# A change to a kernel

A Trainium2 kernel in Tile. Each change is traced through the code before it is run; then its result is given, and at the end why.

## The inputs

From the reference program:

~~~python
D_MODEL = 2048
BATCH = 1
SEQ = 512
DEPTH = 1
N_MIXERS = 4
PLE_DIM = 256
EPS = 1e-6
BLOCK = 128
SWA_HEADS = 32
SWA_KV_HEADS = 4
SWA_HEAD_DIM = 64
SWA_GROUP = SWA_HEADS // SWA_KV_HEADS
SWA_WIDTH = SWA_HEADS * SWA_HEAD_DIM
SWA_KV_WIDTH = SWA_KV_HEADS * SWA_HEAD_DIM
WINDOW = 128
REL_BUCKETS = 32
REL_MAX_DIST = 128
CONV_WIDTH = D_MODEL
CONV_TAPS = 3
SSM_WIDTH = D_MODEL
SSM_GROUP = 16
SSM_STATE = 64
SSM_GROUPS = SSM_WIDTH // SSM_GROUP
DT_MIN = 1e-3
DT_MAX = 1e-1
FOX_HEADS = 32
FOX_HEAD_DIM = 64
FOX_WIDTH = FOX_HEADS * FOX_HEAD_DIM
kernel_name = 'hybrid_swa_conv_s5_fox_trunk'
~~~

The reference program's inputs, by name, type and shape:

~~~text
x: float32 [1, 512, 2048]
p: float32 [1, 1, 512, 256]
norm_g: float32 [1, 2048]
final_g: float32 [2048]
rel_bias: float32 [32, 32]
swa_w_in: float32 [1, 2048, 4608]
swa_w_out: float32 [1, 2048, 2048]
swa_sinks: float32 [1, 32]
conv_w_in: float32 [0, 2048, 8192]
conv_kernel: float32 [0, 3, 2048]
conv_w_out: float32 [0, 2048, 2048]
ssm_w_in: float32 [0, 2048, 4096]
ssm_lam_re: float32 [0, 128, 64]
ssm_lam_im: float32 [0, 128, 64]
ssm_log_dt: float32 [0, 128]
ssm_b_re: float32 [0, 128, 64, 16]
ssm_b_im: float32 [0, 128, 64, 16]
ssm_c_re: float32 [0, 128, 16, 64]
ssm_c_im: float32 [0, 128, 16, 64]
ssm_d: float32 [0, 2048]
ssm_w_glu: float32 [0, 2048, 4096]
ssm_b_glu: float32 [0, 4096]
ssm_w_out: float32 [0, 2048, 2048]
fox_w_in: float32 [0, 2048, 8192]
fox_w_fg: float32 [0, 2048, 32]
fox_b_fg: float32 [0, 32]
fox_w_out: float32 [0, 2048, 2048]
ple_proj: float32 [1, 256, 2048]
ple_norm: float32 [1, 2048]
ple_gate: float32 [1, 2048, 2048]
~~~

## The kernel

This version passes the check below. Parts that the changes do not touch are left out, as marked.

~~~python
from contextlib import ExitStack
from functools import partial as partial_of
import numpy as np
import concourse.bass as bass
import concourse.tile as tile
from concourse import mybir
from concourse._compat import with_exitstack
F32 = mybir.dt.float32
F32R = mybir.dt.float32r
AF = mybir.ActivationFunctionType
ALU = mybir.AluOpType
AX = mybir.AxisListType
PSUM = bass.MemoryType.PSUM
D = 2048
S = 512
P = 128
KC = D // P
NB = S // P
HEADS = 32
KVH = 4
HD = 64
PAIRS = HEADS // 2
TWOS = PAIRS // 2
HB = P // 2
UNITS = S // HB
QB = P // 4
KEYS = P + QB
BUCKETS = 32
MAX_DIST = 128
WINDOW = 128
PLE = 256
EPS = 1e-6
MASKED = -3.0e38
TOEP = 384
WARM = 24
XW = S + 1 + 768
def bucket_of(dist):
    exact = BUCKETS // 2
    d = np.maximum(dist, 1).astype(np.float32)
    large = exact + (
        np.log(d / exact) / np.log(MAX_DIST / exact) * (BUCKETS - exact)
    ).astype(np.int32)
    large = np.minimum(large, BUCKETS - 1)
    return np.where(dist < exact, dist, large).astype(np.int32)
@with_exitstack
def trunk_kernel(ctx: ExitStack, tc: tile.TileContext, a: dict):
    nc = tc.nc
    def pool(name, bufs=1, **kw):
        return ctx.enter_context(tc.tile_pool(name=name, bufs=bufs, **kw))
    ctx.enter_context(tc.manual_schedule(engines={mybir.EngineType.PE, mybir.EngineType.SP}))
    const = pool("const")
    psum = pool("psum", bufs=2, space=PSUM)
    banks_s = ExitStack()
    others = {"s": banks_s.enter_context(tc.tile_pool(name="psum_s", bufs=2, space=PSUM))}
    pn = const.tile([P, KC], F32, name="pn")
    whole = pool("whole", bufs=4)
    wpool = pool("wpool", bufs=3)
    acts = pool("acts", bufs=KC // 2)
    mid = ExitStack()
    more = mid.enter_context(tc.tile_pool(name="more", bufs=KC // 2))
    def quarter(name):
        return whole.tile([P, 4, S], F32, tag="quarter", name=name)
    def bank(name, tag):
        return others.get(tag, psum).tile([P, 512], F32, tag=tag, name=name)
    WE = 1024
    class Weights:
        def __init__(self, ahead):
            self.srcs, self.ahead, self.raw, self.made = [], ahead, [], []
            self.todo, self.asked, self.apart = [], 0, False
        def add(self, src):
            self.srcs.append(src)
        def load(self, upto):
            for i in range(len(self.raw), upto):
                self.raw.append(wpool.tile([P, WE], F32, tag="wraw", name=f"wraw{i}"))
                nc.sync.dma_start(self.raw[i], self.srcs[i])
        def _make(self, i):
            self.load(min(i + 2, len(self.srcs)))
            raw = self.raw[i]
            hi = wpool.tile([P, WE], F32R, tag="whi", name=f"whi{i}")
            lo = wpool.tile([P, WE], F32R, tag="wlo", name=f"wlo{i}")
            nc.scalar.copy(hi, raw)
            nc.vector.tensor_sub(lo, raw, hi.bitcast(F32))
            self.made.append(tuple(t.rearrange("p (k c) -> p k c", k=8) for t in (hi, lo)))
        def get(self, i):
            while self.asked <= min(i + self.ahead, len(self.srcs) - 1):
                self.todo.append(partial_of(self._make, self.asked))
                self.asked += 1
            while self.todo and not (self.apart and i < len(self.made)):
                self.todo.pop(0)()
            return self.made[i]
    W = Weights(ahead=2)
    def mm3(ps, sh, sl, mh, ml, first, last, more=False):
        nc.tensor.matmul(ps, sh, mh, start=first, stop=False, skip_group_check=more)
        nc.tensor.matmul(ps, sh, ml, start=False, stop=False, skip_group_check=more)
        nc.tensor.matmul(ps, sl, mh, start=False, stop=last, skip_group_check=more)
    sinkb = const.tile([P, TWOS], F32, name="sinkb")
    warm = const.tile([P, 1], F32, tag="one", name="warm")
    nc.vector.memset(warm, 1.0)
    nc.scalar.activation(warm, warm, AF.Sqrt)
    ones = nc.const_aps.tensor(1.0, [P, P], mybir.dt.bfloat16)
    warm_ps = bank("warm_ps", "o")
    for _ in range(WARM):
        nc.tensor.matmul(warm_ps[:, :P], ones, ones, start=True, stop=True)
    xh, xl = [], []
    q_ps = {t: bank(f"qps{t}", "p") for t in range(2)}
    blank = quarter("blank")[:, 0, : P // 2]
    nc.vector.memset(blank, 0.0)
    zeros = blank.bitcast(mybir.dt.bfloat16)
    row_of_ones = nc.const_aps.tensor(1.0, [P, S], mybir.dt.bfloat16)
    for t in range(2):
        nc.tensor.matmul(q_ps[t], zeros, row_of_ones, start=True, stop=False, skip_group_check=True)
    kt_ps = [bank(f"ktps{t}", "s") for t in range(2)]
    v_ps = [bank(f"vps{t}", "ttoo"[t]) for t in range(NB)]
    rstd1 = const.tile([P, NB], F32, name="rstd1")
    ssq1 = const.tile([P, NB], F32, tag="sums", name="ssq1")
    def run(gen):
        for _ in gen:
            pass
    def rsqrt_mean(out, ssq, n, nm):
        w = out.shape[-1]
        of = nm if w == 1 else "r"
        ms, rt, y, t = (
            const.tile([P, 1 if w == 1 else NB], F32, tag=f"{v}_{of}", name=f"{v}_{nm}")[:, :w]
# ... lines 124 to 141 left out
    for kind, c in kinds:
        for n in range(2):
            W.add(a["w_gate_in" if kind == "g" else "w_q"][c][:, n * WE : (n + 1) * WE])
    kvq = mid.enter_context(tc.tile_pool(name="kvq", bufs=1))
    rb = kvq.tile([P, S], F32, name="rb")
    pre = ExitStack()
    start_pool = pre.enter_context(tc.tile_pool(name="start", bufs=3))
    front = ExitStack()
    for k in range(KC):
# ... lines 151 to 156 left out
        both = start_pool.tile([P, 2 * 768], F32R, tag="w0s", name=f"w0s{k}")
        high_at, low_at = {512: 0, 0: 256, 256: 512}, {256: 768, 0: 1024, 512: 1280}
        def part_of(at, c, n=256):
            return both[:, at[c] : at[c] + n]
        def two_of(at):
            return both[:, min(at[0], at[256]) : max(at[0], at[256]) + 256].rearrange("p (n c) -> p n c", n=2)
        half = S // 2
        xw = start_pool.tile([P, XW], F32, tag="xw", name=f"xw{k}")
        parts = {0: (0, 2 * half + 1, XW), 1: (0, 3 * half + 1, XW)}.get(k, (0, XW))
        for c0, c1 in zip(parts, parts[1:]):
            nc.sync.dma_start(xw[:, c0:c1], a["first"][k][:, c0:c1])
        xr = xw[:, : 2 * (2 * half + 1)].rearrange("p (n c) -> p n c", n=2)[:, :, :half]
        g1 = xw[:, half : half + 1]
        w_at = {512: half + 1, 0: 3 * half + 1, 256: 4 * half + 1}
        room = acts if k < KC // 2 else more
        h = room.tile([P, S], F32R, tag="ah", name=f"xh{k}")
        l = room.tile([P, S], F32R, tag="al", name=f"xl{k}")
        h2, l2 = (v.rearrange("p (n c) -> p n c", n=2) for v in (h, l))
        def high(n=slice(0, 2)):
            nc.scalar.mul(h2[:, n], xr[:, n], g1)
        def low(n=slice(0, 2)):
            nc.vector.scalar_tensor_tensor(
                out=l2[:, n], in0=xr[:, n], scalar=g1, in1=h2[:, n].bitcast(F32), op0=ALU.mult, op1=ALU.subtract
            )
        def weights(c, n, cast):
            src = xw[:, w_at[c] : w_at[c] + n]
            to, rest = part_of(high_at, c, n), part_of(low_at, c) if n == 256 else two_of(low_at)[:, ::-1]
            cast(to, src)
            if n > 256:
                src, to = src.rearrange("p (n c) -> p n c", n=2), two_of(high_at)
            nc.vector.tensor_sub(rest, src, to.bitcast(F32))
        if k == 0:
            first, second = slice(0, 1), slice(1, 2)
# ... lines 190 to 224 left out
        for t in range(2):
            mm3(kt_ps[t], kh[t], kl[t], h, l, f, e)
        for part in "hl" if f else "lh":
            for t in range(NB):
                c = slice(t * P, (t + 1) * P)
                if part == "h":
                    nc.tensor.matmul(v_ps[t], h[:, c], part_of(high_at, 256, 512), start=f, stop=e, skip_group_check=True)
                else:
# ... lines 233 to 235 left out
        if 3 <= k < 3 + NB:
            t = k - 3
            xn = quarter(f"xn{t}").rearrange("p k t -> p (k t)")
            nc.sync.dma_start(xn, a["x"][t * P : (t + 1) * P, :])
            nc.scalar.activation(xn, xn, AF.Square, accum_out=ssq1[:, t : t + 1])
        if k == 9:
            run(rsqrt_mean(rstd1, ssq1, D, "r1"))
            rdram = tc.dram_tile([NB, P], F32, name="rdram")
            nc.gpsimd.dma_start(rdram.rearrange("t p -> p t"), rstd1)
            nc.gpsimd.dma_start(rb, rdram.rearrange("t p -> (t p)").partition_broadcast(P))
        if k == 10:
            for h in range(4):
                nc.sync.dma_start(sinkb[QB * h : QB * h + QB], a["sinks"][h].partition_broadcast(QB))
            nc.sync.dma_start(pn, a["ple_norm"])
    W.load(3)
    W.get(0)
    Q = {}
    def evac_q(c, ps, to=None):
        to = ps if to is None else to
        d, u = divmod(c, 2)
        if u == 0:
            Q[d] = kvq.tile([P, S // QB, 4, QB], F32R, tag="q", name=f"q{d}", bufs=2)
        halves = slice(0, 64), slice(64, 128)
        def scaled():
            nc.vector.scalar_tensor_tensor(out=to, in0=ps, scalar=HD ** -0.5, in1=rb, op0=ALU.mult, op1=ALU.mult)
        def split(low):
            for e in range(2):
                src = to[halves[e]].rearrange("p (s q) -> p s q", q=QB)
                hi, lo = Q[d][halves[e], :, 2 * u + e], Q[d][halves[1 - e], :, 2 * u + e]
                if low:
                    nc.vector.tensor_sub(lo, src, hi.bitcast(F32))
                else:
                    nc.scalar.copy(hi, src)
        return scaled, partial_of(split, False), partial_of(split, True)
    during = ExitStack()
# ... lines 271 to 276 left out
    first_q = [evac_q(c, q_ps[c], misc[:, 3 * c]) for c in range(2)]
    for part in (first_q[0][0], first_q[1][0], *first_q[0][1:], *first_q[1][1:]):
        part()
    both_kt = kvq.tile([P, 2, S], F32, name="kt")
    kt = [both_kt[:, t] for t in range(2)]
    K = {}
    def make_key(h):
        t, e = divmod(h, 2)
        k = K[h] = kvq.tile([P, S // QB, 2, QB], F32R, tag="k", name=f"k{h}", bufs=2)
        same = slice(64 * e, 64 * e + 64)
        def part(low):
            src = kt[t][same].rearrange("p (j k) -> p j k", k=QB)
            for o in (slice(0, 64), slice(64, 128)):
                if low:
                    nc.vector.tensor_sub(k[o, :, 1], src, k[same, :, 0].bitcast(F32))
                else:
                    nc.scalar.copy(k[o, :, 0], src)
        return partial_of(part, False), partial_of(part, True)
    heads = lambda v: v.rearrange("p (h d) -> p h d", h=KVH)
    V = [kvq.tile([P, KVH, 2, HD], F32R, name=f"V{t}") for t in range(NB)]
    def split(dst, v):
        return (
            lambda: nc.scalar.copy(dst[:, :, 0, :], heads(v)),
            lambda: nc.vector.tensor_sub(dst[:, :, 1, :], heads(v), dst[:, :, 0, :].bitcast(F32)),
        )
    nc.vector.tensor_mul(kt[0], kt_ps[0], rb)
    for part in make_key(0):
        part()
    nc.vector.tensor_mul(kt[1], kt_ps[1], rb)
    full = quarter("values").rearrange("p k (t c) -> p (k t) c", t=2)
    values = [full[:, t] for t in range(NB)]
    for t in range(NB):
# ... lines 309 to 311 left out
        )
    for part in split(V[0], values[0]):
        part()
    relb, tvec = misc[:HEADS, 1, :BUCKETS], misc[:HEADS, 2, :TOEP]
    nc.gpsimd.dma_start(relb, a["rel"])
    nc.gpsimd.memset(tvec, MASKED)
    exact = BUCKETS // 2
    bk = bucket_of(np.arange(WINDOW))
    nc.gpsimd.tensor_copy(tvec[:, P - 1 : P - 1 + exact], relb[:, :exact])
    for b in range(exact, BUCKETS):
        d = np.nonzero(bk == b)[0]
        if len(d):
            lo, n = P - 1 + int(d.min()), len(d)
            nc.gpsimd.tensor_copy(tvec[:, lo : lo + n], relb[:, b : b + 1].to_broadcast([HEADS, n]))
    tdram = tc.dram_tile([HEADS, TOEP], F32, name="tdram")
    nc.gpsimd.dma_start(tdram, tvec)
    pre.close()
    banks_s.close()
    spsum = mid.enter_context(tc.tile_pool(name="psum_w", bufs=1, space=PSUM))
    operands = mid.enter_context(tc.tile_pool(name="operands", bufs=1, reuse_waits="tile"))
    apool = mid.enter_context(tc.tile_pool(name="attn", bufs=1, reuse_waits="tile"))
    U, T, PT, O, gates, biases = {}, {}, {}, {}, {}, {}
    DV = operands.tile([P, NB - 1, 2, KVH * 2 * HD], F32R, name="DV")
    twice = operands.tile([P, KVH * 2 * HD], F32R, name="twice")
    def spread_first():
        src = V[0][:HB].rearrange("p h l d -> p (h l d)").bitcast(F32)
        for o in range(2):
            nc.sync.dma_start(twice[HB * o : HB * o + HB].bitcast(F32), src)
    diffs = {}
    def make_diff(n):
        if n == 1:
            diffs["all"] = quarter("diffs").rearrange("p k t -> p (k t)")
        w = KVH * HD
        v = values[0] if n == 3 else diffs["all"][:, 3 * S + (n - 1) * w : 3 * S + n * w]
        lower, upper = slice(0, HB), slice(HB, P)
        nc.gpsimd.tensor_sub(v[lower], values[n][lower], values[n - 1][lower])
        nc.gpsimd.tensor_sub(v[upper], values[n - 1][upper], values[n][upper])
        dst = diffs["all"][:, (n - 1) * S : n * S].bitcast(F32R)
        diffs[n] = split(dst.rearrange("p (h l d) -> p h l d", h=KVH, l=2), v)
    def spread_diff(n):
        src = diffs["all"][:, (n - 1) * S : n * S]
        for b in range(2):
            for o in range(2):
                nc.sync.dma_start(DV[HB * o : HB * o + HB, n - 1, b].bitcast(F32), src[HB * b : HB * b + HB])
    def first_chores(i, step):
        if step == 0 and i < NB - 1:
            make_diff(i + 1)
        if step == 0 and i == 1:
            spread_first()
        if step and 1 <= i < NB:
            diffs[i][step - 1]()
        if step == 2 and 1 <= i - 1 < NB:
            spread_diff(i - 1)
        if step and 1 <= i - 2 < NB:
            split(V[i - 2], values[i - 2])[step - 1]()
    def load_bias(d):
        biases[d] = apool.tile([P, KEYS], F32, tag="bias", name=f"bias{d}", bufs=2)
        for h in range(4):
            src = bass.AP(
                tensor=tdram.tensor, offset=tdram.offset + (4 * d + h) * TOEP + P - QB, ap=[[1, QB], [1, KEYS]]
            )
            nc.sync.dma_start(biases[d][QB * h : QB * h + QB], src)
    def scores(i):
        d, g = divmod(i, UNITS)
        if g == 4 and d + 1 < TWOS:
            load_bias(d + 1)
        of_keys = K[d // 2].rearrange("p j l k -> p (j l k)")
        s_ps = spsum.tile([P, 2, S], F32, tag="w", name=f"s{i}")
        number = [min(2 * g + u + 1, 5) * QB for u in range(2)]
        for u in range(2):
            first, n = max(2 * g + u - 4, 0), number[u]
            st = Q[d][:, 2 * g + u].rearrange("p h q -> p (h q)")
            nc.tensor.matmul(s_ps[:, u, : 2 * n], st, of_keys[:, first * 2 * QB : (first * QB + n) * 2], start=True, stop=True)
        W = KEYS + 2
        t = apool.tile([P, 2, W], F32, tag="t", name=f"t{i}", bufs=3)
        at = t[:, 0, 0:1]
        def two(of, stride, n):
            return bass.AP(tensor=at.tensor, offset=at.offset + of, ap=[at.ap[0], [stride, 2], [1, n]])
        def by_block(out, u, n):
            of = s_ps[:, u, : 2 * n].rearrange("p (j l k) -> p l j k", l=2, k=QB)
            return out.rearrange("p (j k) -> p j k", k=QB), of[:, 0], of[:, 1]
        late = QB if g >= 2 else 0
        seen = [t[:, 0, 0 : P + 1], t[:, 1, 1 + late : P + 2 + late] if late else t[:, 1, 0 : P + 1]]
        near = P if g else HB
# ... lines 396 to 398 left out
        pr = [t[:, u, 1 + late * u : 1 + late * u + near] for u in range(2)]
        nc.gpsimd.tensor_copy(two(0, W + W - 1 if late else W, 1), sinkb[:, d : d + 1].unsqueeze(1).to_broadcast([P, 2, 1]))
        for u, n in enumerate(number):
            if n < near:
                nc.gpsimd.memset(t[:, u, 1 + n : 1 + near], MASKED)
        yield
        bias = biases[d][:, ::-1]
        if g < 2:
            for u, n in enumerate(number):
                blocks_of, high, low = by_block(t[:, u, 1 : 1 + n], u, n)
                nc.vector.tensor_add(blocks_of, high, bias[:, KEYS - n :].rearrange("p (j k) -> p j k", k=QB))
            for u, n in enumerate(number):
                blocks_of, high, low = by_block(t[:, u, 1 : 1 + n], u, n)
                nc.vector.tensor_add(blocks_of, low, blocks_of)
        else:
            x = t[:, :, 1 : 1 + KEYS].rearrange("p u (j k) -> p u j k", k=QB)
            of = s_ps[:, :, : 2 * KEYS].rearrange("p u (j l k) -> p u l j k", l=2, k=QB)
            spread = bias.rearrange("p (j k) -> p j k", k=QB).unsqueeze(1).to_broadcast([P, 2, KEYS // QB, QB])
            nc.vector.tensor_add(x, of[:, :, 0], spread)
            nc.vector.tensor_add(x, of[:, :, 1], x)
            nc.vector.tensor_max(two(1, W + P, QB), t[:, :, 1 : 1 + QB], t[:, :, 1 + P : 1 + KEYS])
        sm = apool.tile([P, 24], F32, tag="sm", name=f"sm{i}", bufs=4)
        nc.vector.tensor_reduce(sm[:, 0:2], both, axis=AX.X, op=ALU.max, negate=True)
        yield
        for u in range(2):
            su = seen[u]
            nc.scalar.activation(su, su, AF.Exp, bias=sm[:, u : u + 1], accum_out=sm[:, 2 + u : 3 + u])
        yield
        nc.vector.reciprocal(sm[:, 4:6], sm[:, 2:4])
        yield
        for u in range(2):
            nc.scalar.mul(pr[u], pr[u], sm[:, 4 + u : 5 + u])
        yield
        a, v = divmod(i, 2)
        if not v:
            T[a] = operands.tile([P, 512], F32, tag="turned", name=f"turned{a}", bufs=2)
        to = T[a].rearrange("p (j v u q) -> p v u j q", j=4, v=2, u=2)[:, v]
        for u in range(2):
            out, src = to[:, u], pr[u].rearrange("p (j q) -> p j q", q=QB)
            if g == 0:
                out = to[:, 1, 2 * u : 2 * u + 2]
            if late and (g + u) % 2:
                out, src = (w.rearrange("p (x y) q -> p x y q", x=2) for w in (out, src))
                out = out[:, ::-1]
            nc.vector.transpose(out, src)
    apart_of, back = {}, {}
    def within(v, a):
        return v[:, :, QB if a % (UNITS // 2) == 0 else 0 :]
    def send(a):
        apart_of[a] = tc.dram_tile([P, 512], F32, name=f"turned_of{a}")
        nc.scalar.dma_start(*(within(v.rearrange("p (j x) -> p j x", j=4), a) for v in (apart_of[a], T.pop(a))))
    def fetch(a):
        back[a] = operands.tile([P, 512], F32, tag="back", name=f"back{a}", bufs=2)
        src = apart_of.pop(a).rearrange("(h k) (j x) -> j k h x", h=4, j=4)
        for j in range(4):
            to = back[a][QB * j : QB * j + QB].rearrange("p (h x) -> p h x", h=4)
            nc.sync.dma_start(within(to, a), within(src[j], a))
    def turn(i):
        g = i % UNITS
        a, v = divmod(i, 2)
        src = back[a].rearrange("p (h v x) -> p v h x", h=4, v=2)[:, v]
        r = operands.tile([P, 2, 256], F32R, tag="r", name=f"r{i}", bufs=2)
        if g == 0:
            rh, rl = (r[:, l].rearrange("p (h u q) -> p u h q", h=4, u=2) for l in range(2))
            src = src[:, :, QB:]
            lower, upper = slice(0, HB), slice(HB, P)
            nc.scalar.copy(rh[lower, 0], src[lower])
            nc.scalar.copy(rl[upper, 1], src[upper])
            nc.vector.tensor_sub(rh[upper, 0], src[lower], rh[lower, 0].bitcast(F32))
            nc.vector.tensor_sub(rh[upper, 1], src[upper], rl[upper, 1].bitcast(F32))
            nc.scalar.copy(rh[lower, 1], rl[upper, 1].bitcast(F32))
        else:
            rh, rl = (r[:, l].rearrange("p (h x) -> p h x", h=4) for l in range(2))
            nc.scalar.copy(rh, src)
            nc.vector.tensor_sub(rl, src, rh.bitcast(F32))
        yield
        own = None
        if g >= 2:
            own = operands.tile([P, 2, 256], F32R, tag="own", name=f"own{i}", bufs=2)
            rows = slice(0, P) if g % 2 else slice(0, HB)
            flat = lambda v: v[rows].rearrange("p l (u q) -> p (l u) q", q=HB)
            sign = -1 if g % 2 else 1
            nc.gpsimd.affine_select(
                out=flat(own), in_=flat(r).bitcast(F32), pattern=[[0, 8], [sign, HB]], compare_op=ALU.is_ge, fill=0.0,
                base=-HB - 1 if g % 2 else 0, channel_multiplier=-sign,
            )
        PT[i] = (r, own)
        yield
        if own is not None:
            here, there = slice(HB, P), slice(0, HB)
            if g % 2 == 0:
                here, there = there, here
            nc.scalar.copy(own[there, 0], own[here, 1].bitcast(F32))
    def weigh(i):
        d, g = divmod(i, UNITS)
        n, b = divmod(g, 2)
        kv = d // 2
        r, own = PT.pop(i)
        if g == 0:
            U[d] = both_kt if d == 6 else apool.tile([P, 2, S], F32, tag="u", name=f"u{d}", bufs=2)
# ... lines 499 to 505 left out
        for low in range(2 if g else 0):
            nc.tensor.matmul(out, first, r[:, low], start=low == 0, stop=own is None and low == 1)
        if own is not None:
            nc.tensor.matmul(
# ... lines 510 to 512 left out
        if b:
            dst = U[d][:, :, n * P : (n + 1) * P].rearrange("p u (b q) -> p b u q", b=2)
            lower, upper = slice(0, 64), slice(64, 128)
            tmp = apool.tile([P, 2, 2, HB], F32, tag="tmp", name=f"tmp_{i}", bufs=1)
            for e, (o, x) in enumerate(((lower, upper), (upper, lower))):
                nc.scalar.copy(tmp[o], ops[x, :, :, e, :])
            for e, o in enumerate((lower, upper)):
                nc.vector.tensor_add(dst[o], ops[o, :, :, e, :], tmp[o])
        if g == UNITS - 1:
            for c in (2 * d, 2 * d + 1):
                weighed.add(c)
# ... lines 524 to 527 left out
    def gate_value(c):
        src = gates[c // 4][:, c % 4, :]
        nc.vector.scalar_tensor_tensor(
            out=src, in0=src, scalar=0.5, in1=U[c // 2][:, c % 2], op0=ALU.mult, op1=ALU.mult
        )
    def open_gate(c, ps):
        x = gates[c // 4][:, c % 4, :]
        def opened():
            nc.vector.scalar_tensor_tensor(out=x, in0=ps, scalar=1.0, in1=x, op0=ALU.add, op1=ALU.mult)
            open_gates.add(c)
            if c in weighed:
                idle.append(partial_of(gate_value, c))
        return (
            lambda: nc.vector.tensor_mul(x, ps, rb),
            lambda: nc.scalar.activation(ps, x, AF.Tanh, scale=0.5),
            opened,
        )
    def blk(t):
        return slice(t * P, (t + 1) * P)
    rooms = []
    ORDER_OUT, ORDER_PLE = (1, 7, 6, 5, 3, 2, 4), (1, 7, 2, 6, 5, 3, 4)
    summed, copies, adds = {}, [], []
    def block(nm, r, c, jj, m):
        r = r if nm == "w_out" else 3 - r
        return a[nm][2 * (c - 1) + jj, 4 * (r - 1) + m]
    SUMS = [("w_out", 7), ("w_out", 5), ("w_out", 6), ("w_out", 4), ("ple_gate", 7), ("ple_gate", 5)]
    BASE = {7: (1, 2), 5: (1, 1), 6: 7, 4: 6}
    MORE = {7: (2, 2), 5: (1, 2), 6: (1, 1), 4: (2, 1)}
    for nm, p in SUMS:
        for jj in range(2):
            for m in range(4):
                t = summed[nm, p, jj, m] = tc.dram_tile([P, WE], F32, name=f"{nm}_{p}_{jj}_{m}")
                copies.append((t, block(nm, *BASE[p], jj, m) if p in (7, 5) else summed[nm, BASE[p], jj, m]))
                adds.append((t, block(nm, *MORE[p], jj, m)))
    for m in range(4):
        summed["ple_gate", 6, 1, m] = tc.dram_tile([P, WE], F32, name=f"ple_gate_6_1_{m}")
    SUM_STEPS = 2 * len(copies) + 6
    SUMS_EARLY = 16
    def sum_weights(i):
        if i % 2 == 0 and i // 2 < len(copies):
            nc.sync.dma_start(*copies[i // 2])
        elif i % 2 == 1 and 0 <= i // 2 - 3 < len(adds):
            nc.gpsimd.dma_start(*adds[i // 2 - 3], accum_op=ALU.add, max_dma_last_dim=8192)
    class Pieces:
        def __init__(self):
            self.specs, self.base, self.made, self.grown, self.due = [], {}, {}, {}, []
        def add(self, kind, srcs, key=None):
            self.specs.append((kind, srcs, key))
        def _prepare(self, i):
            kind, src, key = self.specs[i]
            if kind in ("grow", "again"):
                t = self.grown[key]
                if kind == "grow":
                    nc.gpsimd.dma_start(t, src, accum_op=ALU.add)
                else:
                    nc.gpsimd.dma_start(t, src)
            else:
                if kind == "seed":
                    t = self.grown[key] = rooms[0].tile([P, WE], F32, tag="grown", name=f"grown{i}", bufs=8)
                else:
                    self.raws += 1
                    if far_from <= i < far_to:
                        t = rooms[0].tile([P, WE], F32, tag="grown", name=f"braw{i}", bufs=8)
                    elif rooms and i >= far_to and self.raws % 4 == 0:
                        t = rooms[0].tile([P, WE], F32, tag="fourth", name=f"braw{i}")
                    else:
                        t = wpool.tile([P, WE], F32, tag="wraw", name=f"braw{i}")
                nc.sync.dma_start(t, src)
            self.base[i] = t
        def _split(self, i):
            raw = self.base.pop(i)
            hi = wpool.tile([P, WE], F32R, tag="whi", name=f"bhi{i}")
            lo = wpool.tile([P, WE], F32R, tag="wlo", name=f"blo{i}")
            n = raw.shape[-1]
            nc.scalar.copy(hi[:, :n], raw)
            nc.vector.tensor_sub(lo[:, :n], raw, hi[:, :n].bitcast(F32))
            self.made[i] = tuple([t[:, :512], t[:, 512:]] for t in (hi, lo))
        def split_last(self, k, hi, lo):
            i = len(self.specs) - 8 + k
            raw = self.base.pop(i)
            nc.scalar.copy(hi, raw)
            nc.vector.tensor_sub(lo, raw, hi.bitcast(F32))
            self.made[i] = tuple([t[:, :512], t[:, 512:]] for t in (hi, lo))
        done = raws = 0
        def ahead(self, i):
            last = len(self.specs) - 9
            for n in range(max(i, 0), min(i + 6, last) + 1):
                kind = self.specs[n][0]
                if n not in self.base and n >= self.done and kind not in ("grow", "again", "emb") and (kind == "seed" or n <= i + (5 if far_from <= n < far_to else 4 if i >= far_to else 3)):
                    self._prepare(n)
            first = at_ple[ORDER_PLE[0], 0][0] - 4
            if first <= i < first + 4 and seeds[i - first] not in self.base:
                self._prepare(seeds[i - first])
            while self.done <= min(i + 2, last):
                self._split(self.done)
                self.done += 1
        def get(self, i):
            self.ahead(i)
            key = self.specs[i][2]
            if key is not None:
                n = next((n for n in range(i + 1, len(self.specs)) if self.specs[n][2] == key), None)
                if n is not None:
                    self.due.append((i + (2 if self.specs[i][0] == "seed" else 3), n))
                    self.due.sort()
            while self.due and self.due[0][0] <= i:
                self._prepare(self.due.pop(0)[1])
            return self.made.pop(i)
    B = Pieces()
    def add_stage(nm, order):
        at = {}
        for p in order:
            for jj in range(2):
                at[p, jj] = []
                for m in range(4):
# ... lines 642 to 647 left out
                    kind = "one" if p not in growing else "seed" if p == growing[0] else "grow"
                    if kind == "grow" and (nm, p, jj, m) in summed:
                        kind = "again"
                    B.add(kind, src, (nm, jj, m) if p in growing else None)
                    if nm == "w_out" and (p, jj, m) in EMBED_AT:
                        at.setdefault("embed", []).append(len(B.specs))
                        B.add("emb", None)
        return at
    EMBEDS = {
        (6, 1): [(1, 1)], (5, 0): [(5, 0)], (5, 1): [(5, 1)], (3, 0): [(3, 0)], (3, 1): [(3, 1)],
    }
    EMBED_AT = [
# ... lines 660 to 665 left out
    class Forms:
        def __init__(self, quarters, nm):
            self.q, self.nm, self.made = quarters, nm, {}
        def steps(self, p):
            self.made[p] = []
            for h in range(2):
# ... lines 672 to 681 left out
                for n in range(2):
                    v = src[:, 2 * n : 2 * n + 2]
                    fh = acts.tile([P, 2, 256], F32R, tag="ah", name=f"fh{self.nm}{p}_{h}{n}")
                    fl = acts.tile([P, 2, 256], F32R, tag="al", name=f"fl{self.nm}{p}_{h}{n}")
# ... lines 686 to 697 left out
    def projections():
        parts = {}
        for m, (kind, c) in enumerate(kinds):
            while any(v in chores for v in parts.get(m - 2, ())):
                chores.pop(0)()
            ps = bank(f"{kind}ps{c}", "p")
            for k in range(KC):
                if m == len(kinds) - 1 and k % 8 == 0:
                    B.ahead(k // 8 - 2)
                if m == len(kinds) - 1 and 2 <= k:
                    next(first_form, None)
                wh, wl = W.get(2 * m + k // 8)
                mm3(ps, wh[:, k % 8, :], wl[:, k % 8, :], xh[k], xl[k], k == 0, k == KC - 1)
                if k == KC - 1:
                    if kind == "g" and c % 4 == 0:
                        gates[c // 4] = quarter(f"gate{c // 4}")
                    parts[m] = (evac_q if kind == "q" else open_gate)(c, ps)
                    chores.extend(parts[m])
                yield
    proj = projections()
    load_bias(0)
    W.apart = True
    for n in range(KC):
        next(proj)
        if n % 4 == 3 and W.todo:
            W.todo.pop(0)()
    blocks = TWOS * UNITS
    def sums_in(i):
        if i == 0:
            return range(0, SUMS_EARLY, 2)
        if i < 4:
            return range(4 * i + 3, min(4 * i + 7, SUMS_EARLY), 2)
        n, of = SUM_STEPS - SUMS_EARLY, blocks
        return range(SUMS_EARLY + (i - 4) * n // of, SUMS_EARLY + (i - 3) * n // of)
    left = KC * (len(kinds) - 1)
    def some(of, n=1):
        for _ in range(min(n, len(of))):
            of.pop(0)()
    softmax = iter(())
    total = left
    turned = iter(())
    for i in range(blocks + 9):
        before, softmax = softmax, scores(i) if i < blocks else iter(())
        value = weigh(i - 9) if 9 <= i else iter(())
        next(value, None)
        next(softmax, None)
        next(turned, None)
        next(before, None)
        next(softmax, None)
        first_chores(i, 0)
        if i in (6, 20, 36):
            idle.extend(make_key(1 + i // 16))
        share = total * (i + 1) // (blocks + 8) - total * i // (blocks + 8) if i < blocks + 8 else 0
        left -= share
        for n in range(max(share, 6)):
            if n < share:
                next(proj)
            if n == 4 and i % 2 == 0 and 2 <= i <= blocks + 0:
                send((i - 2) // 2)
            if n == 2 and i % 2 == 0 and 4 <= i <= blocks + 2:
                fetch((i - 4) // 2)
            if n == 2:
                next(turned, None)
            if n == 1:
                next(before, None)
            if n == 2:
                next(value, None)
            if n == 0:
                some(W.todo)
            if n in (0, 4):
                first_chores(i, 1 + n // 4)
                some(chores or idle)
            if n == 2 and len(chores) > 1:
                some(chores)
            if n == 3:
                next(softmax, None)
            if n == 5:
                next(softmax, None)
            if n == 2:
                turned = turn(i - 7) if 7 <= i < blocks + 7 else iter(())
                next(turned, None)
        if i < blocks + 4:
            for n in sums_in(i):
                sum_weights(n)
    for _ in proj:
        pass
    while chores or idle:
        some(chores or idle)
    during.close()
    mid.close()
    others["s"] = pool("psum_s2", space=PSUM, bufs=2, reuse_waits="tile")
    late = pool("late", reuse_waits="tile")
    rooms.append(late)
    x1s = late.tile([P, 4, NB, 512], F32, name="x1s")
    x1 = [x1s[:, j] for j in range(4)]
    ssq2 = const.tile([P, NB, 4], F32, name="ssq2")
    ssq3 = const.tile([P, NB, 5], F32, name="ssq3")
    chain = {}
    def banks(p, jj, nm):
        if p in (6, 5, 3):
            return chain[jj]
        tag = "sp"[jj] if p not in (7, 2) else "to"[jj]
        ps = [bank(f"{nm}{p}_{jj}_{tb}", tag) for tb in range(2)]
        if p == 1:
            chain[jj] = ps
        return ps
    later = []
    def some_later(parts):
        for _ in range(-(-len(later) // parts)):
            later.pop(0)()
    def unit(p, jj, at, forms, todo, between=lambda m, ps: None):
        ps = banks(p, jj, forms.nm)
        f = forms.made[p]
        first = p not in (6, 5, 3)
        for m in range(4):
            bh, bl = B.get(at[p, jj][m])
            for kk in range(2):
                k = 2 * m + kk
                fh, fl = f[m]
                for tb in range(2):
                    mm3(ps[tb], fh[:, kk, blk(tb)], fl[:, kk, blk(tb)], bh[kk], bl[kk], first and k == 0, k == 7, not first)
            some_later(4 - m)
            todo()
            between(m, ps)
        return ps
    def load_x(j, queue):
        queue.dma_start(x1[j], a["x"].rearrange("(t p) d -> p t d", p=P)[:, :, j * 512 : (j + 1) * 512])
    def partial(nm):
        return late.tile([P, 2, 2, 512], F32, tag="partial", name=nm, bufs=3)
# ... lines 827 to 830 left out
    ROOT_AT = (6, 0, 2), (6, 1, 0)
    def squares(t, j):
        nc.scalar.activation(s2[:, 1, t % 2], x1[j][:, t, :], AF.Square, accum_out=ssq2[:, t, j : j + 1])
    hT, swapped = {}, {}
    SQ = P // 4
    apart, gathered = {}, {}
    def turn_blocks(j, th):
# ... lines 838 to 840 left out
        else:
            t = late.tile([P, WE], F32, tag="e", name=f"blocks{j}_{th}", bufs=2)
        to = t.rearrange("p (a k t q) -> p t k a q", a=4, k=4, t=2)
        for tb in range(2):
            assert not missing[j, 2 * th + tb]
            src = x1[j][:, 2 * th + tb, :].rearrange("p (k a q) -> p k a q", k=4, a=4)
            nc.vector.transpose(to[:, tb], src)
        apart[j, th] = tc.dram_tile([P, WE], F32, name=f"apart{j}_{th}")
        nc.gpsimd.dma_start(apart[j, th], t)
    def gather_blocks(j, th):
        src = apart[j, th].rearrange("(b i) (a x) -> a i b x", b=4, a=4)
        room = s1[:, j % 2] if not th else s7[:, 0 if j == 1 else j % 2] if j != 0 else s2[:, 0]
        to = gathered[j, th] = room.rearrange("p n c -> p (n c)")
        for quad in range(4):
            nc.gpsimd.dma_start(to[SQ * quad : SQ * quad + SQ].rearrange("p (b x) -> p b x", b=4), src[quad])
    def scale_turned(j, th):
        if j not in hT:
            hT[j] = swapped[(j + 2) % 4] = quarter(f"hT{j}")
        src = gathered[j, th].rearrange("p (b k t q) -> p k b t q", b=4, k=4, t=2)
        for n in range(4):
            to = hT[j][:, n, th * 256 : th * 256 + 256].rearrange("p (t b q) -> p b t q", t=2, b=4)
            nc.scalar.mul(to, src[:, n], pn[:, 4 * j + n : 4 * j + n + 1])
    turns_at = {
        (2, 0, 0): [(turn_blocks, 2, 0)], (2, 0, 1): [(turn_blocks, 3, 0)],
# ... lines 865 to 874 left out
    def turns_due(at):
        for part, j, th in turns_at.get(at, ()):
            part(j, th)
    ple_forms = Forms(swapped, "g")
    ple_first = ple_forms.steps(1)
    missing = {(j, t): {(0, 0): 2, (1, 0): 3, (0, 1): 1, (1, 1): 2}[t // 2, j // 2] for j in range(4) for t in range(NB)}
    def add_to_x(j, t, sign, ps):
        xt = x1[j][:, t, :]
        if sign > 0:
            nc.vector.tensor_add(xt, ps, xt)
        else:
            nc.vector.tensor_sub(xt, xt, ps)
        missing[j, t] -= 1
        if not missing[j, t]:
            if j >= 2 and t >= 2:
                squares(t, j)
            else:
                squares_due.append(partial_of(squares, t, j))
    embeds = {
        (c, jj): tc.dram_tile([P, 2, 512], F32, name=f"embeds{c}_{jj}") for c in (1, 5, 3, 4) for jj in range(2)
    }
    class Embedding:
        def __init__(self, at):
            self.at, self.done = at, 0
            flat = lambda v: v.rearrange("p a b c -> p (a b c)")
            v1, v7 = flat(s1), flat(s7)
            self.b1, self.b4, self.b5 = v7[:, :512], v7[:, 512:WE], v7[:, WE:]
            self.b2, self.b3 = v1[:, :WE], v1[:, WE:]
            self.p = s2[:, 0]
            self.forms, self.X, self.temp = {}, {}, {}
            self.next = 0
        def src(self, r, c, jj):
            return a["ple_proj"][(r - 1) * P : r * P, (2 * (c - 1) + jj) * 512 : (2 * (c - 1) + jj + 1) * 512]
        def left(self):
            self.left_of = late.tile([P, 2, 512], F32, tag="spare", name="left_of")
        def prepare(self, step):
            b1, b4, b5 = self.b1, self.b4, self.b5
            (b20, b21), (b30, b31) = ((v[:, :512], v[:, 512:]) for v in (self.b2, self.b3))
            b50, b51 = b5[:, :512], b5[:, 512:]
            load = nc.sync.dma_start
            add = partial_of(nc.gpsimd.dma_start, accum_op=ALU.add)
            src = self.src
            if step == "p":
# ... lines 918 to 946 left out
        def make_forms(self):
            r = self.p
            high, low = (late.tile([P, WE], F32R, tag="e", name=f"p_{v}", bufs=2) for v in ("high", "low"))
            rest = late.tile([P, D], F32R, tag="fg", name="p_rest")
            (a11, a21), (a12, a22) = ((r[:, k, :256], r[:, k, 256:]) for k in range(2))
            at = {
                1: (rest[:, WE : WE + 256], rest[:, WE + 256 : WE + 512]),
                24: (high[:, :512], low[:, :512]), 75: (high[:, 512:], low[:, 512:]), 63: (rest[:, :512], rest[:, 512:WE]),
            }
            self.forms[1] = at[1]
# ... lines 957 to 959 left out
            def split(q, v):
                fh, fl = at[q]
                nc.scalar.copy(fh, v)
                nc.vector.tensor_sub(fl, v, fh.bitcast(F32))
# ... lines 964 to 975 left out
        def times(self, q, piece, half, banks, first=False):
            fh, fl = self.forms[q]
            (bh, bl) = (v[half] for v in piece)
            for tb in range(2):
                mm3(banks[tb], fh[:, blk(tb)], fl[:, blk(tb)], bh, bl, first, True, True)
        def bank_pair(self, name, tag):
            return [bank(f"{name}{self.done}_{tb}", tag) for tb in range(2)]
        def room(self, c):
            return late.tile([P, 2, 512], F32, tag="grown", name=f"made{c}_{self.done}", bufs=8)
        def keep(self, c, jj, fill, to=None):
            to = self.room(c) if to is None else to
            for tb in range(2):
                fill(to[:, tb], tb)
            nc.gpsimd.dma_start(embeds[c, jj], to)
        def slot(self):
            k = self.done
# ... lines 992 to 995 left out
            if k in (4, 8):
                self.times(4, piece, 0, self.Z)
                self.keep(4, jj if k == 8 else 0, lambda to, tb: nc.scalar.copy(to, self.Z[tb]))
            if k in (0, 4):
                self.X = self.bank_pair("eX", "t")
# ... lines 1001 to 1004 left out
            elif k in (1, 5):
                self.times(2, piece, 0, self.O)
                self.times(6, piece, 1, self.X)
                self.keep(1, jj, lambda to, tb: nc.scalar.copy(to, self.O[tb]))
                self.Y = self.bank_pair("eY", "o")
                for tb in range(2):
# ... lines 1011 to 1019 left out
            elif k in (3, 7):
                self.W = self.bank_pair("eW", "o")
                self.times(5, piece, 0, self.W, True)
                self.keep(5, jj, lambda to, tb: nc.vector.tensor_add(to, self.W[tb], self.left_of[:, tb]))
                self.keep(3, jj, lambda to, tb: nc.vector.tensor_add(to, self.W[tb], to), self.upper)
                self.Z = self.bank_pair("eZ", "o")
# ... lines 1026 to 1033 left out
    def add_y(p, jj, tb, ps):
        c11, c12, c21, c22 = ((2 * v + jj, 2 * u + tb) for u in range(2) for v in range(2))
        whither = {
            1: [(c11, -1)], 2: [(c11, 1)], 7: [(c22, 1), (c21, -1)], 6: [(c21, -1)], 5: [(c22, 1)], 3: [(c12, 1)],
            4: [(c21, 1)],
        }[p]
        for (j, t), sign in whither:
            add_to_x(j, t, sign, ps)
# ... lines 1042 to 1045 left out
    waiting = {(7, 0): (1, 0), (6, 0): (1, 1)}
    held = {}
    fg = None
    last_out = ExitStack()
    for n, p in enumerate(ORDER_OUT):
# ... lines 1051 to 1057 left out
        for jj in range(2):
            later.extend(held.pop(waiting.get((p, jj)), ()))
            calls = iter(range(4))
            def between(m, ps):
                if (p, jj, m) in EMBED_AT:
                    embedding.slot()
# ... lines 1064 to 1097 left out
    power = const.tile([P, NB], F32, name="power")
    nc.gpsimd.memset(power, -0.5)
    def power_of_mean(out, ssq, nm):
        w = out.shape[-1]
        ms = const.tile([P, NB], F32, tag="ms_r", name=f"ms_{nm}")[:, :w]
        nc.vector.tensor_scalar(ms, ssq, 1.0 / D, EPS, op0=ALU.mult, op1=ALU.add)
        yield
        nc.gpsimd.tensor_tensor(out, ms, power[:, :w], op=ALU.pow)
    rstd2 = const.tile([P, NB], F32, name="rstd2")
    ss2 = const.tile([P, NB], F32, tag="sums", name="ss2")
    done = {t: 0 for t in range(NB)}
    embed_of = {}
    def load_embeds(c, jj):
        t = embed_of[c, jj] = late.tile([P, 2, 512], F32, tag="e", name=f"e{c}_{jj}", bufs=2)
        nc.sync.dma_start(t, embeds[c, jj])
    def embeds_for(of, which):
        return {t: embed_of[of, which][:, t % 2] for t in ((2, 3) if of == 5 else (0, 1))}
# ... lines 1115 to 1142 left out
    def gain(j):
        return fg[:, j * 512 : (j + 1) * 512]
    def by_gain(t, j):
        nc.vector.tensor_mul(x1[j][:, t, :], x1[j][:, t, :], gain(j))
    def store(t, j):
        nc.sync.dma_start(a["out"][t * P : (t + 1) * P, j * 512 : (j + 1) * 512], x1[j][:, t, :])
    def row(t, j, yn):
        xt = x1[j][:, t, :]
        nc.vector.scalar_tensor_tensor(out=xt, in0=xt, scalar=yn, in1=gain(j), op0=ALU.mult, op1=ALU.mult)
# ... lines 1152 to 1171 left out
    def gate_later(*v):
        zs = gate(*v)
        steps = [[partial_of(next, z, None) for z in zs] for _ in range(4 if v[0] == "sum" else 3)]
        if v[0] in (5, 3, "sum"):
            moved.append(steps.pop())
        if v[0] == "sum":
            moves.extend(steps.pop())
        if v[:2] == (5, 0):
            steps.insert(0, [lambda: None])
        later[:0] = [step for of in steps for step in of]
# ... lines 1182 to 1186 left out
    def open_bank(jj, tb, tag, c=slice(0, 512)):
        ps = opened[jj, tb, c.start] = bank(f"open{jj}_{tb}_{c.start}", tag)
        nc.scalar.mul(ps[:, c], s2[:, jj, tb, c], -1.0)
# ... lines 1190 to 1192 left out
    def split_last(k):
        if k % 2 == 0:
            rooms4[k // 2] = quarter(f"last{k}").rearrange("p k t -> p (k t)").bitcast(F32R)
        tag = {"tag": "grown", "bufs": 8} if k else {"tag": "spare"}
        lo = late.tile([P, WE], F32R, name=f"low{k}", **tag)
        B.split_last(k, rooms4[k // 2][:, k % 2 * WE : (k % 2 + 1) * WE], lo)
    for n, p in enumerate(ORDER_PLE[:-1]):
# ... lines 1200 to 1207 left out
        for jj in range(2):
            calls = iter(range(4))
            def todo():
# ... lines 1211 to 1222 left out
                if (p, jj, step) == (3, 1, 0):
                    fg = late.tile([P, D], F32, tag="fg", name="fg")
# ... lines 1225 to 1251 left out
            def between(m, ps):
                if (p, m) == (7, 3):
                    gate(p, jj, ps, None)
                if (p, jj, m) == (6, 1, 1):
                    later.append(partial_of(gate_later, "sum", 0, None, embeds_for(1, 0)))
# ... lines 1257 to 1273 left out
    def block(jj, tb, c=slice(0, 512), share=1.0):
        ps = opened[jj, tb, c.start]
        for k in range(8):
            fh, fl = f[k // 2]
            bh, bl = B.made[at_ple[4, jj][k // 2]]
            mm3(
                ps[:, c], fh[:, k % 2, blk(tb)], fl[:, k % 2, blk(tb)], bh[k % 2][:, c], bl[k % 2][:, c],
                False, k == 7, True,
            )
        return gated(2 + tb, jj, ps[:, c], s2[:, jj, tb, c], embed_of[4, jj][:, tb], c, share)
# ... lines 1284 to 1292 left out
    yn2 = const.tile([P, 3], F32, name="yn2")
    ssum = const.tile([P, 3], F32, name="ssum")
    nc.gpsimd.memset(power[:, 3:], 0.5)
    def rows_by_gain(t):
        for j in (2, 3):
            row(t, j, yn2[:, t : t + 1])
            store(t, j)
    def rows_by_root(t, js):
        for j in js:
            nc.scalar.mul(x1[j][:, t, :], x1[j][:, t, :], yn2[:, t : t + 1])
            store(t, j)
# ... lines 1304 to 1343 left out
    base, yn = (const.tile([P, 1], F32, name=f"{v}_3") for v in ("base", "yn"))
# ... lines 1345 to 1360 left out
    def scaled(x):
        nc.vector.tensor_scalar_mul(x, x, yn)
    xs = [x1[j][:, 3, :] for j in range(4)]
    def scaled_by_gain(x, c):
        nc.vector.scalar_tensor_tensor(out=x, in0=x, scalar=yn, in1=gain(1)[:, c], op0=ALU.mult, op1=ALU.mult)
# ... lines 1366 to 1378 left out
    tiles = lambda v: f(v.reshape(KC, P, -1, P).transpose(2, 1, 0, 3).reshape(-1, P, KC * P))
# ... lines 1380 to 1407 left out
def kernel(**inputs):
# ... lines 1409 to 1412 left out
    for name, v in laid_out(inputs).items():
        arrays[f"in_{name}"] = v
        aps[name] = nc.dram_tensor(f"in_{name}", v.shape, mybir.dt.from_np(v.dtype), kind="ExternalInput").ap()
    aps["out"] = nc.dram_tensor("out_0", (S, D), F32, kind="ExternalOutput").ap()
# ... lines 1417 to 1421 left out
~~~

## The check

Each version is built for the chip and then run in the instruction-level simulator with its race detector on. The run must end, and the outputs must be finite and agree with the reference within bounds. A version can fail by a data race, a semaphore race, a deadlock, NaN or inf, wrong values, a read of memory that it has not written, or a refusal by the build. The simulator fills memory that was never written with NaN and refuses most reads of bytes that still belong to an earlier tile. Tile gives a tile its slot at its first write; tiles of one tag take their slots in the order in which the code first writes them, while other ready work may be reordered; a deadlock over slots is found when the kernel is built. The race detector takes semaphore waits and drains, with what follows from them, as order. Queue order serves between TensorE's matmuls and transposes, except in the row-tile case below; on another engine it does not order a compute instruction's write after an earlier compute instruction's read, whatever the distance. It also counts as data races, when nothing orders them, two engines on one PSUM bank and 32-partition quadrant, reads included; two matmuls from different row tiles of one tiling mode into one bank and quadrant; and two Pool instructions in which different Q7 cores both read or both write the same 16 partitions, the cores being counted from each operand's start partition. A wait on an engine's compute instruction covers its earlier compute instructions. Most reads of SBUF or PSUM bytes last written under another tensor's name are refused, padding included.

## Change 1, to the kernel above

~~~diff
--- before.py
+++ after.py
@@ -76,8 +76,7 @@
         def _make(self, i):
             self.load(min(i + 2, len(self.srcs)))
             raw = self.raw[i]
-            hi = wpool.tile([P, WE], F32R, tag="whi", name=f"whi{i}")
-            lo = wpool.tile([P, WE], F32R, tag="wlo", name=f"wlo{i}")
+            hi, lo = (wpool.tile([P, WE], F32R, tag=f"w{v}", name=f"w{v}{i}", bufs=2) for v in ("hi", "lo"))
             nc.scalar.copy(hi, raw)
             nc.vector.tensor_sub(lo, raw, hi.bitcast(F32))
             self.made.append(tuple(t.rearrange("p (k c) -> p k c", k=8) for t in (hi, lo)))
@@ -429,10 +428,10 @@
         for u in range(2):
             nc.scalar.mul(pr[u], pr[u], sm[:, 4 + u : 5 + u])
         yield
-        a, v = divmod(i, 2)
+        a, v = divmod(i, 4)
         if not v:
-            T[a] = operands.tile([P, 512], F32, tag="turned", name=f"turned{a}", bufs=2)
-        to = T[a].rearrange("p (j v u q) -> p v u j q", j=4, v=2, u=2)[:, v]
+            T[a] = wpool.tile([P, WE], F32R, tag="third" + ("hi", "lo")[a % 2], name=f"turned{a}", bufs=1).bitcast(F32)
+        to = T[a].rearrange("p (j v u q) -> p v u j q", j=4, v=4, u=2)[:, v]
         for u in range(2):
             out, src = to[:, u], pr[u].rearrange("p (j q) -> p j q", q=QB)
             if g == 0:
@@ -441,22 +440,23 @@
                 out, src = (w.rearrange("p (x y) q -> p x y q", x=2) for w in (out, src))
                 out = out[:, ::-1]
             nc.vector.transpose(out, src)
-    apart_of, back = {}, {}
-    def within(v, a):
-        return v[:, :, QB if a % (UNITS // 2) == 0 else 0 :]
-    def send(a):
-        apart_of[a] = tc.dram_tile([P, 512], F32, name=f"turned_of{a}")
-        nc.scalar.dma_start(*(within(v.rearrange("p (j x) -> p j x", j=4), a) for v in (apart_of[a], T.pop(a))))
-    def fetch(a):
-        back[a] = operands.tile([P, 512], F32, tag="back", name=f"back{a}", bufs=2)
-        src = apart_of.pop(a).rearrange("(h k) (j x) -> j k h x", h=4, j=4)
-        for j in range(4):
-            to = back[a][QB * j : QB * j + QB].rearrange("p (h x) -> p h x", h=4)
-            nc.sync.dma_start(within(to, a), within(src[j], a))
+    back = {}
+    def blocks_of(a):
+        back[a] = operands.tile([P, 1024], F32, tag="back", name=f"back{a}", bufs=2)
+        skip = QB if a % (UNITS // 4) == 0 else 0
+        part = lambda t, x, y: t[QB * x : QB * x + QB].rearrange("p (h x) -> p h x", h=4)[:, y, skip:]
+        return [(part(back[a], (h + by) % 4, h), part(T[a], h, (h + by) % 4)) for by in range(4) for h in range(4)]
+    def move(a):
+        parts = blocks_of(a)
+        for to, src in parts[4:]:
+            nc.sync.dma_start(to, src)
+        for to, src in parts[:4]:
+            nc.gpsimd.tensor_copy(to, src)
+        T.pop(a)
     def turn(i):
         g = i % UNITS
-        a, v = divmod(i, 2)
-        src = back[a].rearrange("p (h v x) -> p v h x", h=4, v=2)[:, v]
+        a, v = divmod(i, 4)
+        src = back[a].rearrange("p (h v x) -> p v h x", h=4, v=4)[:, v]
         r = operands.tile([P, 2, 256], F32R, tag="r", name=f"r{i}", bufs=2)
         if g == 0:
             rh, rl = (r[:, l].rearrange("p (h u q) -> p u h q", h=4, u=2) for l in range(2))
@@ -596,8 +596,8 @@
             self.base[i] = t
         def _split(self, i):
             raw = self.base.pop(i)
-            hi = wpool.tile([P, WE], F32R, tag="whi", name=f"bhi{i}")
-            lo = wpool.tile([P, WE], F32R, tag="wlo", name=f"blo{i}")
+            tag, bufs = ("third", 1) if i % 3 == 2 else ("w", 2)
+            hi, lo = (wpool.tile([P, WE], F32R, tag=tag + v, name=f"b{v}{i}", bufs=bufs) for v in ("hi", "lo"))
             n = raw.shape[-1]
             nc.scalar.copy(hi[:, :n], raw)
             nc.vector.tensor_sub(lo[:, :n], raw, hi[:, :n].bitcast(F32))
@@ -752,10 +752,8 @@
         for n in range(max(share, 6)):
             if n < share:
                 next(proj)
-            if n == 4 and i % 2 == 0 and 2 <= i <= blocks + 0:
-                send((i - 2) // 2)
-            if n == 2 and i % 2 == 0 and 4 <= i <= blocks + 2:
-                fetch((i - 4) // 2)
+            if n == 1 and i % 4 == 1 and 5 <= i <= blocks + 1:
+                move((i - 5) // 4)
             if n == 2:
                 next(turned, None)
             if n == 1:
~~~

### Trace

1. Hunks in order.
   - `_make`: tags `whi`/`wlo` drop from three slots to two.
   - `scores`: T[a] now covers four units (`divmod(i, 4)`). It is a [P, 1024] F32R tile viewed as F32, in wpool tag `thirdhi` (a even) or `thirdlo` (a odd), bufs=1.
   - `within`/`send`/`fetch` and the DRAM tile go. `blocks_of` and `move` come in: 12 SP DMAs and 4 Pool copies into `back`, now [P, 1024].
   - `turn`: v=4.
   - `_split`: pieces with i%3==2 use `third*`, the others `w*`.
   - Loop: `move((i-5)//4)` at n==1, i%4==1, 5..65.

2. Space. wpool was 3 raw + 3 hi + 3 lo tiles of 4 KiB. It is now 3 + 2 + 2 + 1 + 1, again nine, 36 KiB. In `operands`, `turned` loses 2×2 KiB and `back` gains 2×2 KiB. The net is zero.

3. Layout. The transpose gives T[32h+k, j, v, u, q]. The `part` lambda splits 1024 into h=4 by x=256, with x = 64v + 32u + q. The pair is back group (h+by)%4, column h, from T group h, column (h+by)%4, so back[j, h] = T[h, j], as the old DRAM round trip gave. `by` is the outer loop, so `parts[:4]` are the by=0 pairs, where group equals column, and Pool never crosses partitions. `turn` reads `p (h v x) -> p v h x` with x=64, which matches.

4. Unwritten bytes. For g==0 only `to[:, 1, 2 * u : 2 * u + 2]` is written: u=0 gives j 0,1 and u=1 gives j 2,3. So x<32 of each j stays unwritten in v=0. g==0 occurs at i=0, 8, ..., which is a even with v=0. `skip = QB if a % (UNITS // 4) == 0` has UNITS=8, so a%2==0 drops exactly x<32. `turn` with g==0 takes `src[:, :, QB:]`. For g≥1, near=128 and all four j are written, with masked memsets where n<near. No unwritten byte is read.

5. Timing of T. `scores(i)` has five yields. In iteration i the parts run at the two leading nexts, n==3 and n==5. In i+1 the scaling runs at the leading `next(before)` and the transpose at n==1. For a=0 the transposes fall in iterations 1..4, and `move(0)` is at iteration 5, n==1, before `next(before)` transposes unit 4 into T[1], the other tag. For a=7, units 28..31 transpose in 29..32 and move is at 33. For a=15, units 60..63 transpose in 61..64 and move is at 65. T[2] takes T[0]'s slot at iteration 9, after move(0).

6. Timing of `back`. `turn(i-7)` first reads at n==2 of iteration i. Unit 0 reads at 7 and unit 60 at 67, both after their moves. back[2] is written at 13, and back[0] is last read by turn(3) at 10. Two slots suffice, and move(15) still falls inside the loop, which ends at 72.

7. Do two `w` slots deadlock in `_make`? W.get(0) makes 0, 1, 2. Writing whi2 waits for the matmuls on whi0, which are coded later. At `W.get(0)` ACT and DVE are not in `manual_schedule`, so other ready work passes. PE's matmuls on piece 0 need only piece 0. SP: raw3 waits for make(0). raw5 is loaded in make(4), coded from get(2) on, and waits for make(2), hence for piece 0's matmuls, already coded. In general raw k waits for make(k-3), which waits for matmuls of k-5, and these precede the load in the code. The PE and SP orders therefore form no cycle; the effect is less lookahead.

8. Handover to B. In the last projection `B.ahead(-2)` splits 0 and `ahead(-1)` splits 1, both in `w`. They wait for the last two W pieces, whose matmuls need neither. Their raws wait on make of the last W pieces, which rest on earlier matmuls. Piece 2 is the first in `third`; it is split at get(0), after the loop, and T[14] and T[15] were last read at iterations 61 and 65.

9. B steady state. Pieces i, i+1, i+2 are live. The `w` order is 0, 1, 3, 4, 6, 7: 3 takes 0's slot at get(1) and 4 takes 1's at get(2). In `third`, 5 takes 2's at get(3). Each split reuses the slot of i-3, the same lifetime as three rotating slots gave. `slot` is partly left out; the order in which it and `unit` call get is taken no further.

10. SP order around `move`. Its 12 DMAs wait for transposes of units up to 4a+3, whose score matmuls, biases and weights are all coded earlier, and for back[a-2]'s readers in iteration 4a+2 or before. Nothing needed comes later on SP. The removed ACT DMA and DRAM hop carried only T→back dependencies, and these are now direct tile dependencies. As the Trainium skill's DMA page states, only the full completion count means that data has landed. Tile generates those waits, one set of accesses per destination block, and no two blocks overlap.

11. The new Pool copies. Start partitions 0, 32, 64, 96 with 32 rows each; both operands are F32 in SBUF, so the GPSIMD ban on PSUM is not touched. The Trainium skill's GPSIMD page says consecutive Pool instructions do not order the cores. Could a different core touch the same data? The copy for group 1 starts at partition 32, while the neighbouring `sinkb` copy spans all partitions from 0, so core numbering differs on rows 32..63. That copy handles `sinkb` and `t`, while `move` handles T and `back`. No other Pool instruction touches T or `back`, and earlier tiles in the `back` slots were written by Pool with the same starts. If the check counts by partition without regard to bytes, the `make_diff` upper halves (start 64) beside full-height sink copies show the same pattern with no printed wait. The doubt stays small but is not zero.

12. Operands. DVE transposes write the F32 view of an F32R tile in 32×32 blocks, j step 256 elements, q contiguous. The DMAs are 32 partitions of 896 or 1024 bytes, F32 to F32. `blocks_of` inside `scores` is local and does not clash. Later `third` tiles of B are F32R, written by ACT and DVE before the matmuls.

13. Weighing. No certain fault was found. The riskiest new accesses are the partial-partition Pool copies beside the full-height ones. After them comes the two-slot lookahead, closed by the raw chain in step 7. The forecast is that the version should pass.

Verdict before the run: it passes the check (chance of passing: 75 in 100).

### Result

The version deadlocked.

~~~text
DeadlockException: Deadlock detected!
Tile whi12_1453 (needed by I-1455, InstTensorCopy from kernel.py::80) is waiting for a slot of tag 'whi' of pool 'wpool' (bufs=2); all of that tag's slots are held by whi10_1329, whi11_1383.
Tile wraw15_1628 (needed by I-1629, InstDMACopy from kernel.py::75) is waiting for a slot of tag 'wraw' of pool 'wpool' (bufs=3); all of that tag's slots are held by wraw12_1381, wraw13_1451, wraw14_1566.
If the tiles on a line above must be live at the same time, raise bufs= for their tag or give some of them another tag.
  line 1415, in kernel: with tile.TileContext(nc) as tc, tc.manual_schedule(engines={mybir.EngineType.PE}):
~~~

## Trying a fix

The message says `whi12` waits for `whi10` or `whi11`; `wraw15` is the follower, behind make(12). With `ahead=2`, `get(10)` queues make(12), so its copy is coded before piece 10's matmuls end. ACT work coded behind that copy likely stands too, such as `own[there, 0]` for a following `weigh`, which PE must pass to finish piece 10. That closes a circle. The third slot gave this lead room; `bufs=2` in `_make` removed it. A repair can code each split after the matmuls that free its slot: `ahead=1` does so and keeps the third slots for T. `B.ahead(k // 8 - 2)` has the same slip: it codes piece 0's split before piece 58's matmuls. It must move one half later, also so that `whi59` stays in front.

~~~diff
--- before.py
+++ after.py
@@ -88,5 +88,5 @@
                 self.todo.pop(0)()
             return self.made[i]
-    W = Weights(ahead=2)
+    W = Weights(ahead=1)
     def mm3(ps, sh, sl, mh, ml, first, last, more=False):
         nc.tensor.matmul(ps, sh, mh, start=first, stop=False, skip_group_check=more)
@@ -704,5 +704,5 @@
             for k in range(KC):
                 if m == len(kinds) - 1 and k % 8 == 0:
-                    B.ahead(k // 8 - 2)
+                    B.ahead(k // 8 - 3)
                 if m == len(kinds) - 1 and 2 <= k:
                     next(first_form, None)
~~~

Each split of W now reuses a slot whose matmuls are all coded earlier, so ACT, DVE and SP have nothing later to wait for. At the handover, piece 0 takes `whi58`'s slot at k == 8, and piece 1 takes `whi59`'s in `get(0)`. No space is added. The risks are left-out lines that lean on the earlier lead, the reading of ACT's order, and a race in `move` that the deadlock hid. A pass is more likely than not. Chance of passing: 69 in 100.

The patched version passed the check.

The run confirms that a shorter lead ends the deadlock; it names no step of the guessed ACT circle, and the patched version was not run on a chip. `ahead=1` cures the fault for the check and gives up a piece of lookahead. "It must move one half later" is unproven. With `ahead=1` the split at `k == 0` would take `whi57`'s slot, and `whi59`, coded after it, would then claim `whi58`'s slot before piece 58's matmuls are all coded. The hunk removes that early claim, but no run shows that it would deadlock. The numbers 58 and 59 rest on the left-out list `kinds`.

## Why change 1 failed

The rule is a count of slots: `get(i)` with `ahead=2` keeps pieces i, i+1 and i+2 in demand, and the change left two slots for them. Before it, `bufs=3` of `wpool` gave each of the three its own. With `ahead=1`, piece i+1 takes the slot of piece i-1, whose matmuls are already traced. What keeps PE from finishing the older piece is named by no message.

On a chip. The build stops while the instructions are being ordered, so no program exists and nothing reaches a chip.

The trace in hindsight. Step 7 went wrong. It found the early claim on `whi0` and closed it with "PE's matmuls on piece 0 need only piece 0" and "the effect is less lookahead". It assumed that other ready work always passes the waiting copy, and that the raw chain alone decides. Its raw count was right. It left out the other PE work between a piece's matmuls: `next(softmax, None)` and `next(value, None)` alternate with `next(proj)`, and `some(W.todo)` runs at `n == 0`.

Early tracing alone is not fatal: the message shows that the pieces up to 11 got slots. Step 8's handover was never reached as it describes it, since the build stopped earlier and the patched version moves `B.ahead` one half later. No run shows whether it would have held with `ahead=2`.

Step 13 rested its forecast on the same raw chain and was wrong with it. Step 10's "Nothing needed comes later on SP" is not contradicted: the same moves stand in the patched version. The Pool copies of step 11 stand there too, and the check met no race in them.

To carry over. When a change cuts the slots of a prefetched tag, compare `bufs` with the pieces in demand, the current one plus `ahead`. If a write can be traced before the last reader of the slot it takes, follow the other in-order work interleaved with that reader before calling it mere lost lookahead.
